# A change to a kernel

A Trainium2 kernel in raw Bass. Each change is traced through the code before it is run; then its result is given, and at the end why.

## The inputs

From the reference program:

~~~python
D_MODEL = 1024
BATCH = 1
SEQ = 256
DEPTH = 1
DEC_BATCH = 8
DEC_SEQ = 8
PAST_LEN = 2048
PAGE_SIZE = 128
MIX_WIDTH = D_MODEL
A_WIDTH = MIX_WIDTH // 2
A_HEADS = 4
A_HEAD_DIM = A_WIDTH // A_HEADS
CHUNK = 128
B_WIDTH = MIX_WIDTH - A_WIDTH
SSD_HEAD_DIM = 64
SSD_HEADS = B_WIDTH // SSD_HEAD_DIM
SSD_GROUPS = 2
HEADS_PER_GROUP = SSD_HEADS // SSD_GROUPS
SSD_STATE = 128
CONV_K = 4
CONV_DIM = B_WIDTH + 2 * SSD_GROUPS * SSD_STATE
IN_DIM = 2 * A_WIDTH + B_WIDTH + CONV_DIM + SSD_HEADS
N_EXPERTS = 32
TOP_K = 4
D_FF = D_MODEL
SWIGLU_LIMIT = 7.0
SWIGLU_ALPHA = 1.702
EXPERT_BLOCK = 128
EPS = 1e-6
kernel_name = 'hymba_gmlp_ssd_moe_adaln_step'
~~~

The reference program's inputs, by name, type and shape:

~~~text
x_prompt: float32 [1, 256, 1024]
x_sample: float32 [8, 8, 1024]
c_prompt: float32 [1, 1024]
c_sample: float32 [8, 1024]
state_ssm: float32 [1, 8, 8, 64, 128]
state_conv: float32 [1, 8, 3, 1024]
w_ada: float32 [1, 1024, 6144]
b_ada: float32 [1, 6144]
g_mix: float32 [1, 1024]
w_in: float32 [1, 1024, 2568]
g_v_a: float32 [1, 512]
w_spatial: float32 [1, 4, 128, 128]
b_spatial: float32 [1, 4, 128]
g_out_a: float32 [1, 512]
conv_w: float32 [1, 4, 1024]
conv_b: float32 [1, 1024]
dt_bias: float32 [1, 8]
a_log: float32 [1, 8]
d_skip: float32 [1, 8]
g_out_b: float32 [1, 512]
w_out: float32 [1, 1024, 1024]
g_ffn: float32 [1, 1024]
w_router: float32 [1, 1024, 32]
b_router: float32 [1, 32]
w_gate: float32 [1, 32, 1024, 1024]
b_gate: float32 [1, 32, 1024]
w_up: float32 [1, 32, 1024, 1024]
b_up: float32 [1, 32, 1024]
w_down: float32 [1, 32, 1024, 1024]
b_down: float32 [1, 32, 1024]
g_final: float32 [1024]
~~~

## The kernel

This version passes the check below. Parts that the changes do not touch are left out, as marked.

~~~python
from contextlib import ExitStack
import numpy as np
import concourse.bass as bass
from concourse import mybir
ALU = mybir.AluOpType
ACT = mybir.ActivationFunctionType
AX = mybir.AxisListType
F32 = mybir.dt.float32
I32 = mybir.dt.int32
U32 = mybir.dt.uint32
P = 128
D = 1024
KC = D // P
# ... lines 14 to 16 left out
TS = NSEQ * SL
T = TP + TS
# ... lines 19 to 45 left out
LOAD = CHUNKS * D
# ... lines 47 to 50 left out
PAIRS = NE // 2
# ... lines 52 to 86 left out
    out, at = {}, 0
# ... lines 88 to 91 left out
VEC, VECW = layout([("c", KC * (1 + NSEQ)), ("b_ada", 48), ("g_mix", KC), ("g_ffn", KC), ("g_final", KC),
# ... lines 93 to 97 left out
CON, CONW = layout([("ones", P), ("ident", P), ("upto", P), ("after", P), ("before", P),
                    ("upto_s", TS), ("after_s", TS), ("seq", NSEQ), ("rep", TS), ("iota", WIDE), ("thr", PASSES), ("eidx", P),
                    ("inv", NE), ("inv2", 2 * NE), ("tie", NE), ("tie_col", 1), ("gather32", NE)])
CONF = CON["upto"][0]
def constants():
# ... lines 103 to 105 left out
    def put(name, a):
        at = CON[name][0]
        out[:a.shape[0], at:at + a.shape[1]] = a
    ks, ms = k[:TS], m[:, :TS]
    same = ks // SL == ms // SL
    put("upto", (k <= m).astype(np.float32))
    put("after", (k > m).astype(np.float32))
    put("ident", (k == m).astype(np.float32))
    put("ones", np.ones((P, P), np.float32))
# ... lines 115 to 123 left out
    for half in range(2):
        at = CON["inv2"][0]
# ... lines 126 to 144 left out
VB = (2, 4, 5)
ZB = (2, 4, 5)
UB = (5, 2, 3)
LB = (6, 0)
GB = 1
YB = (3, 3, 6)
SPATIAL = (1, 7, 6)
CATB_B = (0, 1, 6)
CATB_A = (7, 3, 0)
STATEB = (5, 2, 0, 1)
HALF_SEQ = NSEQ // 2
# ... lines 156 to 162 stand in the diff
    def __call__(self, ins):
        self.count = self.count + 1
        self.n += 1
        ins.then_inc(self.sem, 1)
        self.eng.wait_ge(self.sem, self.count)
def wait(eng, sem, count):
    if not (isinstance(count, int) and count <= 0):
        eng.wait_ge(sem, count)
def turns(engine_loop, body):
    even = max(UNEVEN) // UNROLL + 1
    for i in range(even):
# ... lines 174 to 177 left out
def further_pairs(engine, there, begin, body, again):
    with engine.If(there(engine, 0) == 1):
        begin()
        body(0)
        with engine.If(there(engine, 1) == 1):
            with engine.Fori(1, MORE_PAIRS) as i:
                with engine.If(there(engine, i) == 1):
                    body(i)
        again()
def build(nc, d, out):
    with ExitStack() as ctx:
        arena = ctx.enter_context(nc.sbuf_tensor("arena", [P, ARENA], F32))
        used = [0]
        def view(at, shape, rows=P):
            n = int(np.prod(shape))
            ap = arena[0:rows, at:at + n]
# ... lines 194 to 207 left out
        row, row_at = sb([ROWW])
        assert row_at == extra_at + LOAD - AW and ROW["g_v"] == (0, AW)
        extra = view(extra_at, [LOAD])
        con, _ = sb([CONW])
        xT, _ = sb([KC, T])
# ... lines 213 to 220 left out
        cat, cat_at = sb([NT, D])
        htok = cat[:, 0:2]
        htok_s = view(cat_at + 2 * D, [AW])
# ... lines 224 to 231 left out
        rstd = tiny([T])
        rtok = tiny([NT])
        eps = tiny([1])
# ... lines 235 to 255 left out
        at = moe_at
# ... lines 257 to 259 left out
        for name, shape in [("X", [D]), ("g", [D]), ("s", [D]), ("y", [D]), ("selT", [T]), ("selw", [NT, 2 * CAP]),
# ... lines 261 to 317 left out
        y_sq = view(ring_at + spare[0] * LOAD, [KC, T])
        y_fin = view(ring_at + spare[1] * LOAD, [KC, T])
        ps = ctx.enter_context(nc.psum_tensor("ps", [P, 8, 512], F32))
        block_sems = {}
        def sem(name):
            if name not in block_sems:
                block_sems[name] = ctx.enter_context(nc.semaphore(name))
            return block_sems[name]
        def vc(name, shape=None, rows=P):
            a, w = VEC[name]
            ap = vec[0:rows, a:a + w]
            return ap if shape is None else ap.rearrange("p (a b) -> p a b", a=shape)
        def cn(name, rows=P, width=None):
            a, w = CON[name]
            return con[0:rows, a:a + (width or w)]
        def rw(name, rows=P):
            a, w = ROW[name]
            return row[0:rows, a:a + w]
        def wide(ap, axis, n):
            shape = list(ap.shape)
            ap = ap.unsqueeze(axis)
            shape.insert(axis, n)
            return ap.to_broadcast(shape)
        conv_w = vc("conv_w", TAPS)
        conv_b = vc("conv_b")
        b_in, b_down = vc("b_in"), vc("b_down")
        bada = vc("b_ada", 6)
        w_router = vc("w_router", KC)
        w_dt = vec[:, VEC["w_dt"][0]:VEC["w_dt"][0] + (KC - 1) * H + 32]
        w_sp = vc("w_sp", AH)
        prev = vc("prev", KC * NSEQ)
# ... lines 349 to 352 left out
        def line_seq(m, first, n):
            return line[:, m, SEQ0:CONVW].rearrange("p (b w) -> p b w", w=PAD + SL)[:, :, first:first + n]
# ... lines 355 to 360 left out
        x_sq, meansq, var_ready, root_ready, xn_ready = (sem(n) for n in ("x_sq", "meansq", "var_ready", "root_ready", "xn_ready"))
# ... lines 362 to 389 left out
            sem(n) for n in ("soft_in", "soft_out", "place_mm", "oh_ready", "more_mm", "more_ready",
                             "place_read", "more_read", "flag_ready"))
        tables_read = sem("tables_read")
        sel_ready, selw_ready, pick_ready, x_mm, x_ready = (
            sem(n) for n in ("sel_ready", "selw_ready", "pick_ready", "x_mm", "x_ready"))
        g_ready, sig_ready, act_ready, a_tr, actT_ready, y_ready, selT_tr, selT_ready, comb_mm, comb_added = (
            sem(n) for n in ("g_ready", "sig_ready", "act_ready", "a_tr", "actT_ready", "y_ready", "selT_tr", "selT_ready",
                             "comb_mm", "comb_added"))
        half_mm, act_half, a_tr_half, actT_half, down_half, half_copied = (
            sem(n) for n in ("half_mm", "act_half", "a_tr_half", "actT_half", "down_half", "half_copied"))
        x2_ready, xs2_ready, f_sq, root_done, yfin = (
# ... lines 401 to 407 stand in the diff
        w_front = d["w_front"]
        w_exp = d["w_exp"]
        def split_landed(k):
            return front_landed[k - SPLIT]
        def split_count(q, k):
            return 16 * (len(range(k - SPLIT, NF, FS)) + q - (PAIRS - UNROLL) + 1)
        def pair_slots(i, j):
            at = i if isinstance(i, int) else STEADY
            return [exp_slot((at * UNROLL + j) * PER + k) for k in range(PER)]
        def pair_loads(i, j):
            if isinstance(i, int):
# ... lines 419 to 423 left out
        def chunk(slot, kk):
            return room(slot)[:, kk * D:(kk + 1) * D]
        def exp_source(k, e):
            return w_exp[bass.ds(e(k % 2), 1), k // 2].rearrange("e p n -> p (e n)")
        def there(eng, i):
# ... lines 429 to 433 left out
        yT = out["yT"].rearrange("(c p) t -> p c t", p=P)
        block = ctx.enter_context(nc.Block())
        @block.sync
        def _(sp):
            sp.dma_start(xT, d["xT"].rearrange("(c p) t -> p c t", p=P)).then_inc(ld_x, 16)
            sp.dma_start(vec[:, 0:VECF], d["vec"][:, 0:VECF]).then_inc(ld_first, 16)
            sp.dma_start(con[:, 0:CONF], d["con"][:, 0:CONF]).then_inc(ld_first, 16)
# ... lines 441 to 448 left out
            def load_split(k, e, slots):
                w = [exp_source(k + s, e) for s in range(2)]
                for part in range(2):
                    c = slice(part * LOAD // 2, (part + 1) * LOAD // 2)
# ... lines 453 to 455 left out
            for u in range(NF):
# ... lines 457 to 459 left out
                if u == FIRST["xbc"] + 1:
                    sp.dma_start(con[:, CONF:], d["con"][:, CONF:]).then_inc(ld_con, 16)
# ... lines 462 to 544 left out
                es = [sp.value_load(expert_i[0:1, bass.ds(at, 1)], min_val=0, max_val=NE - 1) for at in listed(sp, i)]
                for k in range(PER):
                    if isinstance(i, int) and i == 0 and k < RING:
                        sp.wait_ge(exp_used, PAIRS * PER)
                    else:
                        behind = RING if k >= RING or isinstance(i, int) else (PER - RING if k < PER - RING else PER)
                        sp.wait_ge(exp_used, i * PER + (PAIRS * PER + k - behind + 1))
                    load_unit(k, lambda s: es[s], SLOT[k % RING])
            def store_y(first, last, count):
                sp.wait_ge(yfin, count)
                sp.dma_start(yT[:, first:last], y_fin[:, first:last]).then_inc(st_y, 16)
            def stored():
# ... lines 557 to 566 stand in the diff
            sp.wait_ge(st_conv, 16)
        @block.tensor
        def _(pe):
            def mm(o, l, r, start=True, stop=True):
                return pe.matmul(o, l, r, start=start, stop=stop, skip_group_check=True)
            def landed(u):
                pe.wait_ge(front_landed[u % FS], 16 * (u // FS + 1))
            def unit(u, c=2):
                return front[:, u % FS, :].rearrange("p (c n) -> p c n", c=c)
            def keep_warm(bank, n):
                for _ in range(n):
                    mm(ps[:, bank, 0:256], cn("ones"), con[:, 0:256])
            def mean_square(bank):
                for k in range(KC):
                    last = mm(ps[:, bank, 0:T], cn("ones"), sq[:, k, :], k == 0, k == KC - 1)
                last.then_inc(meansq, 1)
# ... lines 583 to 595 left out
            def ada_turn(n, s, bank):
                pe.wait_ge(adat_ready, n + 1)
                for c in range(0, AW, P):
                    last = pe.transpose(ps[:, bank, c:c + P], adat[:, n % 2, c:c + P], cn("ident"))
# ... lines 600 to 649 left out
            mm(ps[0:TS, 2, 64:64 + AH], cn("rep", SL), vc("b_sp")[0:SL, :]).then_inc(rep_mm, 1)
            def project(name, t, bank):
                t0, n = TILES[t]
                for k in range(KC):
# ... lines 654 to 659 left out
                    else:
                        for q in range(2):
                            c = slice(q * 256, (q + 1) * 256)
# ... lines 663 to 698 left out
            def turn_cat(t, bank, first, done):
                n = TILES[t][1]
                for m in range(4):
                    last = pe.transpose(ps[:, bank, m * P:m * P + n], cat[0:n, t, (first + m) * P:(first + m + 1) * P],
                                        cn("ident", n, n))
                last.then_inc(done, 1)
            def add_states(b):
                if b >= 2:
                    pe.wait_ge(sn_copied, 2 * (b - 1))
                for g in range(G):
                    for half in range(2):
                        rows = slice(half * TS // 2, (half + 1) * TS // 2)
                        last = mm(ps[:, STATEB[2 * (b % 2) + half], g * 256:(g + 1) * 256],
                                  bmask[rows, g, half * HALF_SEQ + b, :], xw_sample[rows, g * 256:(g + 1) * 256])
                last.then_inc(sn_mm, 1)
            pe.wait_ge(xbc_ready, KC)
            for t, (t0, n) in enumerate(TILES):
# ... lines 716 to 719 left out
                for m in range(4):
                    pe.transpose(ps[0:n, x_bank, m * P:(m + 1) * P], xbcT[:, m, t0:t0 + n], cn("ident"))
                for g in range(G):
                    last = pe.transpose(ps[0:n, b_bank, g * P:(g + 1) * P], xbcT[:, 4 + g, t0:t0 + n], cn("ident"))
# ... lines 724 to 731 left out
            mm(ps[:, 3, 6 * H:7 * H], cn("ones"), dta[:, 1, :])
            mm(ps[:, 3, 64:64 + NSEQ * H].rearrange("p (b h) -> p b h", b=NSEQ), cn("ones", TS), dseq[0:TS]).then_inc(decay_mm, 1)
# ... lines 734 to 799 left out
            def turn_token(t, k, src):
                n = TILES[t][1]
                if t < 2:
                    return pe.transpose(ps[:, HTOK[t] + k // 4, (k % 4) * P:(k % 4 + 1) * P], src, cn("ident"))
                dst = ps[k // 4 * n:k // 4 * n + n, HTOK[t], (k % 4) * P:(k % 4 + 1) * P]
                return pe.transpose(dst, src, cn("ident")) if k < 4 else mm(dst, src, cn("ident"))
            def shift_terms():
# ... lines 807 to 811 left out
                for k in range(KC):
                    turn_token(0, k, ada[:, SH_F, k, 0:1].to_broadcast([P, P]))
# ... lines 814 to 821 left out
            for m in range(KC):
# ... lines 823 to 843 left out
                if m == 6:
                    pe.wait_ge(logT_ready, 1)
                    logits_by_token(rstd)
# ... lines 847 to 866 left out
            for t, (t0, n) in enumerate(TILES):
                for c in range(0, P, n):
                    for j in (0, KC - 1):
                        last = mm(ps[c:c + n, 4, t:t + 1], sq[:, j, t0:t0 + n], cn("ones", P, 1), (t, j) == (0, 0), j > 0)
            last.then_inc(meansq, 1)
# ... lines 872 to 878 left out
            for t, (t0, n) in enumerate(TILES):
                for s in range(t + 1):
                    for c in range(0, P, n):
                        last = mm(ps[c:c + n, 4, t * NE:(t + 1) * NE], cn("before" if s == t else "ones", n if s == t else P, n),
                                  picked[0:TILES[s][1], s, :], s == 0, s == t)
            for t, (t0, n) in enumerate(TILES):
                last = mm(ps[:, 4, NT * NE:(NT + 1) * NE], cn("ones", n), picked[0:n, t, :], t == 0, t == NT - 1)
# ... lines 886 to 889 left out
            def gather(q):
# ... lines 891 to 898 left out
                for k in range(KC // 2):
                    for h in range(2):
                        rows = slice(h * TS, (h + 1) * TS)
                        last = mm(ps[:, 6 + h, k * P:(k + 1) * P], htok_s[rows, k * P:(k + 1) * P],
                                  moe["sel"][rows, 2, :], False, True)
                last.then_inc(x_mm, 1)
            def turn_act():
                for k in range(KC):
                    last = pe.transpose(ps[:, k // 4, (k % 4) * P:(k % 4 + 1) * P], A[:, k, :], cn("ident"))
                last.then_inc(a_tr, 1)
            def tiles_of(widths):
                wa = widths[0]
                tile_w = CAP if wa == CAP else NARROW
                return wa, [(slice(at, at + tile_w), 0 if at < wa else 1) for at in range(0, P, tile_w)]
# ... lines 913 to 916 left out
            def down_part(p, slots, widths, ks, quarter=None, bank=None):
                wa, tiles = tiles_of(widths)
                r = slice(0, 2) if quarter is None else slice(quarter, quarter + 1)
                w = [room(slots[2 * p + s]).rearrange("p (r k n) -> p r k n", r=2, k=KC) for s in range(2)]
                for k in ks:
                    for c, s in tiles:
                        if bank is None:
                            o = ps[c, 4 + p, :].rearrange("p (r n) -> p r n", r=2)[:, r]
                        else:
                            o = ps[c, bank, 0:D // 4].rearrange("p (r n) -> p r n", r=1)
# ... lines 927 to 952 left out
            def product(m, bank, rows, loads, slots, biases, widths=(CAP, CAP), between=None, half_done=None, q=None, lead=False):
# ... lines 954 to 957 left out
                for p in range(KC // CHUNKS):
# ... lines 959 to 966 left out
                    for at, (kk, half) in enumerate(order):
# ... lines 968 to 970 left out
                        for c, s in tiles:
                            last = mm(ps[c, bank + half, :], rows[:, CHUNKS * p + kk, c], w[s][kk][:, half * AW:(half + 1) * AW],
# ... lines 973 to 985 left out
            def turn_sel(q):
                pe.wait_ge(selw_ready, q + 1)
                for t, (t0, r) in enumerate(TILES):
                    last = pe.transpose(ps[:, 7, t0:t0 + r], moe["selw"][0:r, t, :], cn("ident", r, r))
                last.then_inc(selT_tr, 1)
            def pair(q, slots, loads, serial=False):
                first = isinstance(q, int) and q == 0
# ... lines 993 to 995 left out
                if first:
# ... lines 997 to 1002 left out
                if not first:
# ... lines 1004 to 1006 left out
                product(0, 0, X, loads[0:PER // 3], slots[0:PER // 3], (0, 1) if first else (0, 1, 2, 3), w,
                        (lambda: pe.wait_ge(x_ready, 1)) if first else None, lead=first)
                if first:
                    turn_table()
                product(1, 2, X, loads[PER // 3:2 * PER // 3], slots[PER // 3:2 * PER // 3], (2, 3) if first else (), w,
                        sort_table if first else None, q=q if split else None)
# ... lines 1013 to 1018 left out
                if not serial and not first:
# ... lines 1020 to 1026 left out
                down(loads[2 * PER // 3:PER], slots[2 * PER // 3:PER], w, later_middle, q if split else None, first)
            def last_down_bias():
                mm(ps[:, 4, :], moe["pick"][0:NE, :], b_down[0:NE, :], True, False)
                for quarter, bank in ((0, 5), (1, 6)):
                    c = slice(quarter * D // 4, (quarter + 1) * D // 4)
                    mm(ps[:, bank, 0:D // 4], moe["pick"][NE:2 * NE, :], b_down[NE:2 * NE, c], True, False)
            def last_pair(slots, loads):
# ... lines 1034 to 1042 left out
                def turn_half(h):
# ... lines 1044 to 1047 left out
                    for k in range(4 * h, 4 * h + 4):
                        last = pe.transpose(ps[:, h, (k % 4) * P:(k % 4 + 1) * P], A[:, k, :], cn("ident"))
# ... lines 1050 to 1060 left out
                down_part(0, slots, w, range(KC // 2, KC), 0)
                down_rest_landed(0, q)
                down_part(0, slots, w, range(KC), 1)
                down_landed(1, loads, slots)
                down_part(1, slots, w, range(KC), 0, 5).then_inc(down_half, 1)
                pe.wait_ge(selT_ready, q + 1)
                pe.wait_ge(half_copied, 2)
                combine_last((0, 1, 2, 3))
                down_rest_landed(1, q)
                down_part(1, slots, w, range(KC), 1, 6)
                pe.wait_ge(half_copied, 3)
                combine_last((4, 5))
# ... lines 1073 to 1083 stand in the diff
                pe.wait_ge(perm_ready, 1)
                mm(ps[:, 5, P:P + NE], cn("eidx", NE), perm[0:NE, :])
                mm(ps[0:NE, 5, 0:1], perm[0:NE, :], count[0:NE, :])
                pe.wait_ge(table_ready, 1)
                for t, (t0, n) in enumerate(TILES):
                    last = pe.transpose(ps[0:2 * NE, 4, t0:t0 + n], table[0:n, :, t], cn("ident", n, n))
                last.then_inc(tableT_mm, 1)
            def sort_table():
                pe.wait_ge(tableT_ready, 1)
                for t, (t0, n) in enumerate(TILES):
                    for c in range(0, P, n):
                        last = mm(ps[c:c + n, 4, 2 * NE * t:2 * NE * (t + 1)], tableT[0:2 * NE, t0:t0 + n], perm2[0:2 * NE, :])
# ... lines 1096 to 1098 left out
                for p in range(1, nf):
                    last = mm(ps[0:NE, 5, 8 + p:8 + nf], cn("ones", NE, NE), flag[0:NE, 0:nf - p], False, p == nf - 1)
                last.then_inc(place_mm, 1)
            def further_blocks():
                pe.wait_ge(oh_ready, 1)
                pe.wait_ge(comb_added, KC)
                for q, (l, r) in enumerate([(cn("eidx", NE), oh), (cn("ones", NE), ohb), (cn("ones", NE), oh)]):
# ... lines 1106 to 1110 left out
            def pe_turn(i):
                for j in range(UNROLL):
                    loads, slots = pair_loads(i, j), pair_slots(i, j)
                    if isinstance(i, int) and i * UNROLL + j == LAST:
                        last_pair(slots, loads)
                    else:
                        pair(i * UNROLL + j, slots, loads)
            turns(pe.Fori, pe_turn)
            final_sums(0)
            pe.wait_ge(more_ready, 1)
            def more_pair(i):
                loads = [i * (32 if k % RING < PER - RING else 16) +
# ... lines 1123 to 1129 stand in the diff
            step = Steps(act, act_steps)
            def root(k, ap):
                act.wait_ge(var_ready, k)
                A(ap, ap, ACT.Sqrt).then_inc(root_ready, 1)
            def modulate(k, shift):
                act.wait_ge(gain_ready, k)
                for m in range(KC):
                    act.wait_ge(xn_ready, 2 * (k - 1) + m // 4 + 1)
                    A(hT[:, m, 0:TP], hT[:, m, 0:TP], ACT.Identity, bias=ada[:, shift, m, 0:1],
                      scale=gain[:, m, 0:1]).then_inc(hp_ready, 1)
            act.wait_ge(ld_first, 32)
            act.wait_ge(c_zero, 1)
            A(csil[:, :, 0:9], vc("c", KC), ACT.Silu).then_inc(c_ready, 1)
            root(1, rstd)
            def copy_ada(n, bank):
# ... lines 1145 to 1147 left out
                A(adat[:, n % 2, :], ps[:, bank, :], ACT.Copy).then_inc(adat_ready, 1)
# ... lines 1149 to 1166 left out
            for i in range(KC):
                m = (i + 4) % KC
                act.wait_ge(xbc_mm, i + 1)
                A(line[:, m, PAD:SEQ0], ps[:, XBC[i], 0:TP], ACT.Copy)
                A(line_seq(m, PAD, SL), ps[:, XBC[i], TP:T].rearrange("p (b w) -> p b w", w=SL), ACT.Copy).then_inc(xbc_line, 1)
# ... lines 1172 to 1174 left out
                A(cacc[:, i % 2, :], line[:, m, 0:CONVN], ACT.Identity, bias=conv_b[:, m:m + 1],
                  scale=conv_w[:, 0, m:m + 1]).then_inc(conv_begun, 1)
# ... lines 1177 to 1179 left out
            A(dtT, ps[:, 3, 0:T], ACT.Copy).then_inc(dtT_ready, 1)
# ... lines 1181 to 1186 left out
            A(dte, dte, ACT.Exp, scale=-1.0).then_inc(dt_exp, 1)
            act.wait_ge(dt_one, 1)
            A(dtx, dtu, ACT.Ln).then_inc(dt_ln, 1)
            def square_x1(m):
                act.wait_ge(x1_ready, m + 1)
                A(xg[:, m, 0:TP], xT[:, m, 0:TP], ACT.Copy, scale=gain[:, m, 0:1]).then_inc(hp_ready, 1)
                A(sq[:, m, :], xT[:, m, :], ACT.Square).then_inc(x1_sq, 1)
            copy_ada(2, 7)
            for t, (t0, n) in enumerate(TILES):
                x_bank, b_bank = XB[t]
                act.wait_ge(xb_tr, t + 1)
                A(xs[0:n, t, :], ps[0:n, x_bank, :], ACT.Copy)
                A(btok[0:n, t, :], ps[0:n, b_bank, 0:G * P], ACT.Copy).then_inc(xb_tok, 1)
# ... lines 1200 to 1228 left out
            A(st0, ps[:, 7, :], ACT.Copy).then_inc(st0_ready, 1)
# ... lines 1230 to 1254 left out
            def copy_states(b):
                act.wait_ge(sn_mm, b + 1)
                for half in range(2):
                    if b:
                        act.wait_ge(sn_added, 2 * (b - 1) + half + 1)
                    A(snew[:, half, :], ps[:, STATEB[2 * (b % 2) + half], :], ACT.Copy).then_inc(sn_copied, 1)
            def copy_shift():
                act.wait_ge(logit_mm, 1)
                A(rstd[:, 0:TP], ps[:, 7, 0:1].to_broadcast([P, TP]), ACT.Copy)
                A(rstd[:, TP:T].rearrange("p (b j) -> p b j", b=NSEQ), wide(ps[:, 7, 1:1 + NSEQ], 2, SL), ACT.Copy).then_inc(logT_ready, 1)
                act.wait_ge(h_tr, 1)
                for t in range(2):
                    A(htok[:, t, :].rearrange("p (a b) -> p a b", a=2), ps[:, HTOK[0]:HTOK[0] + 2, :], ACT.Copy)
                A(htok_s, ps[:, HTOK[2], :], ACT.Copy).then_inc(htok_ready, 1)
# ... lines 1269 to 1275 left out
            A(logT, ps[:, 7, 0:T], ACT.Copy).then_inc(logT_ready, 1)
# ... lines 1277 to 1279 left out
            def from_banks(bank, name, done):
                A(moe[name].rearrange("p (a b) -> p a b", a=2), ps[:, bank:bank + 2, :], ACT.Copy).then_inc(done, 1)
# ... lines 1282 to 1284 left out
            def sigmoid(q):
                act.wait_ge(g_ready, q + 1)
                A(moe["s"], moe["g"], ACT.Sigmoid, scale=ALPHA).then_inc(sig_ready, 1)
# ... lines 1288 to 1290 left out
            def copy_sel(q):
                act.wait_ge(selT_tr, q + 1)
                A(moe["selT"], ps[:, 7, 0:T], ACT.Copy).then_inc(selT_ready, 1)
# ... lines 1294 to 1297 left out
            A(moe["X"][:, 0:AW], ps[:, 6, :], ACT.Copy).then_inc(half_copied, 1)
            A(moe["X"][:, AW:D], ps[:, 7, :], ACT.Copy).then_inc(x_ready, 1)
# ... lines 1300 to 1310 left out
            def last_copies():
                q = LAST
                for h in range(2):
                    if h == 0:
                        act.wait_ge(a_tr, q + 1)
                    else:
                        act.wait_ge(a_tr_half, 1)
                    A(moe["g"][:, h * AW:(h + 1) * AW], ps[:, h, :], ACT.Copy).then_inc(actT_half if h == 0 else actT_ready, 1)
                copy_sel(q)
                A(rstd[:, 0:1], eps, ACT.Sqrt)
                act.wait_ge(exp_used, q * PER + PER - 2)
                A(moe["y"][:, 0:AW], ps[:, 4, :], ACT.Copy).then_inc(half_copied, 1)
                act.wait_ge(down_half, 1)
# ... lines 1324 to 1329 stand in the diff
                for m in range(q, q + 2):
                    act.wait_ge(x2_ready, m + 1)
# ... lines 1332 to 1348 stand in the diff
                    copy(i + PAIRS)
            further_pairs(act, there, lambda: None, more_pair, lambda: squares(1))
        @block.vector
        def _(dve):
            V = nc.vector
            step = Steps(dve, dve_steps)
            def tt(o, a, b, op):
                return V.tensor_tensor(o, a, b, op)
            def inverse_root(k, o, src, n):
                V.tensor_scalar(o, src, 1.0 / n, EPS, ALU.mult, ALU.add).then_inc(var_ready, 1)
                dve.wait_ge(root_ready, k)
                step(V.reciprocal(o, o))
            def ada_rows(s, bank):
# ... lines 1362 to 1364 left out
                for h in range(2):
                    part = ada[:, s, 4 * h:4 * h + 4]
                    ins = tt(part, turned_sums[:, 0, h], wide(bada[:, s, 4 * h:4 * h + 4], 2, 9), ALU.add)
# ... lines 1368 to 1373 left out
            def gains(k, s, g):
                dve.wait_ge(ada_ready, {SC_M: 2, SC_F: 5}[s])
                V.scalar_tensor_tensor(gain, ada[:, s], 1.0, wide(vc(g), 2, 9), ALU.add, ALU.mult).then_inc(gain_ready, 1)
# ... lines 1377 to 1379 left out
            def modulate_sample(k, s):
                for q in (0, 4):
                    h = by_seq(hT[:, q:q + 4])
                    dve.wait_ge(xn_ready, 2 * (k - 1) + q // 4 + 1)
                    step(tt(h, h, wide(gain[:, q:q + 4, 1:9], 3, SL), ALU.mult))
                    tt(h, h, wide(ada[:, s, q:q + 4, 1:9], 3, SL), ALU.add).then_inc(hs_ready, 1)
            def normed(k, bank):
                dve.wait_ge(meansq, k)
                inverse_root({1: 1, 2: 5}[k], rstd, ps[:, bank, 0:T], D)
                for q in (0, 4):
                    tt(hT[:, q:q + 4], xT[:, q:q + 4], wide(rstd, 1, 4), ALU.mult).then_inc(xn_ready, 1)
            V.memset(eps, EPS)
            V.memset(csil, 0.0).then_inc(c_zero, 1)
            dve.wait_ge(ld_x, 16)
            tt(sq, xT, xT, ALU.mult).then_inc(x_sq, 1)
# ... lines 1395 to 1413 left out
            step(tt(dtx[:, 0:2, :], ps[:, 3, 320:320 + 2 * H].rearrange("p (t h) -> p t h", t=2), wide(rw("dt_bias"), 1, 2), ALU.add))
# ... lines 1415 to 1426 left out
            step(V.scalar_tensor_tensor(dta, dt, -1.0, wide(ea, 1, NT), ALU.mult, ALU.mult))
            tt(dseq[0:TS], wide(dta[0:TS, 2, :], 1, NSEQ), wide(cn("seq", TS), 2, H), ALU.mult).then_inc(dta_ready, 1)
            dve.wait_ge(dta_ready, 1)
            def decay_sel(i):
# ... lines 1431 to 1434 left out
                tt(sel_l[0:n, :, 0:n], wide(after(t), 1, H), wide(dta[0:n, t, :], 2, n), ALU.mult).then_inc(sl_ready, 1)
            def scores(i):
# ... lines 1437 to 1441 left out
                tt(gm[0:n, :, 0:n], ps[0:n, GB, 0:G * P].rearrange("p (g l) -> p g l", g=G)[:, :, 0:n], wide(upto(t), 1, G),
# ... lines 1443 to 1447 left out
                for g in range(G):
                    ins = tt(mdec[0:n, 4 * g:4 * g + 4, 0:n], Lx[0:n, 4 * g:4 * g + 4, 0:n], wide(gm[0:n, g, 0:n], 1, 4), ALU.mult)
# ... lines 1450 to 1452 left out
            def weight_x(t):
                n = TILES[t][1]
                tt(heads(xdt[0:n, t, :]), heads(xs[0:n, t, :]), wide(dt[0:n, t, :], 2, HD), ALU.mult).then_inc(xdt_ready, 1)
            def decay_x(t):
                n = TILES[t][1]
                tt(heads(xw_prompt[:, t, :] if t < 2 else xw_sample[0:TS]), heads(xdt[0:n, t, :]), wide(dec[0:n, 2 * t * H:(2 * t + 1) * H], 2, HD),
                   ALU.mult).then_inc(xw_ready, 1)
            def y_sum(i):
# ... lines 1461 to 1464 left out
                dst = cat[0:n, t, AW:D]
                if t:
                    step(tt(heads(xs[0:n, t, :]), heads(ps[0:n, 7 if t == 2 else 3, :]),
                            wide(dec[0:n, (2 * t + 1) * H:(2 * t + 2) * H], 2, HD), ALU.mult))
                    step(tt(dst, dst, xs[0:n, t, :], ALU.add))
                tt(dst, dst, ps[0:n, YB[i], :], ALU.add).then_inc(y_read, 1)
            def gate_b(t):
                n = TILES[t][1]
                dve.wait_ge(z_silu, t + 1)
                dst = cat[0:n, t, AW:D]
                tt(dst, dst, zs[0:n, t, :], ALU.mult).then_inc(gb_ready, 1)
            def add_bias(t):
                n = TILES[t][1]
                dve.wait_ge(s_mm, t + 1)
                tt(cat[0:n, t, 0:AW].rearrange("p (h e) -> p h e", h=AH), ps[0:n, SPATIAL[t], :].rearrange("p (h e) -> p h e", h=AH),
                   wide(bsp[0:n, t, :], 2, P), ALU.add).then_inc(s_read, 1)
# ... lines 1481 to 1485 left out
            def turned(t, bank, first, tr, count, done):
                t0, n = TILES[t]
                dve.wait_ge(tr, count)
                tt(catT[:, first:first + 4, t0:t0 + n], ps[:, bank, :].rearrange("p (m l) -> p m l", m=4)[:, :, 0:n],
                   wide(vc("g_cat")[:, first:first + 4], 2, n), ALU.mult).then_inc(done, 1)
            both = slice(0, 2)
# ... lines 1492 to 1498 left out
            def v_norm():
                dve.wait_ge(root_ready, 2)
                step(V.reciprocal(ssv, ssv))
                for rows, ts, n in ((P, both, 2), (TS, slice(2, 3), 1)):
                    v4 = vg[0:rows, ts].rearrange("p t (h e) -> p (t h) e", h=AH)
                    step(tt(v4, v4, wide(ssv[0:rows, ts].rearrange("p t h -> p (t h)"), 2, P), ALU.mult))
                    ins = tt(vg[0:rows, ts], vg[0:rows, ts], wide(rw("g_v", rows), 1, n), ALU.mult)
# ... lines 1506 to 1510 left out
            step(tt(w_sp, w_sp, wide(cn("upto"), 1, AH), ALU.mult))
            for h in range(AH):
                tt(wblk[0:TS, h, :].rearrange("p (b j) -> p b j", b=NSEQ), wide(ps[0:TS, 2, h * SL:(h + 1) * SL], 1, NSEQ),
                   cn("upto_s", TS).rearrange("p (b j) -> p b j", b=NSEQ), ALU.mult)
            for t in range(2):
                V.tensor_copy(bsp[:, t, :], vc("b_sp"))
# ... lines 1517 to 1536 left out
            step(tt(heads(st1), heads(st0), wide(dec[:, 6 * H:7 * H], 2, HD), ALU.mult))
# ... lines 1538 to 1569 left out
            def residual(m, src, gate, done):
                step(V.scalar_tensor_tensor(xT[:, m, 0:TP], src[:, 0:TP], ada[:, gate, m, 0:1], xT[:, m, 0:TP], ALU.mult, ALU.add))
                step(tt(tmp64.rearrange("p (b j) -> p b j", b=NSEQ), src[:, TP:T].rearrange("p (b j) -> p b j", b=NSEQ),
                        wide(ada[:, gate, m, 1:9], 2, SL), ALU.mult))
                tt(xT[:, m, TP:T], xT[:, m, TP:T], tmp64, ALU.add).then_inc(done, 1)
# ... lines 1575 to 1590 left out
            V.tensor_copy(htok_s.rearrange("p (k b j) -> p k b j", k=KC, b=NSEQ), wide(ada[:, SH_F, :, 1:9], 3, SL))
            for m in range(KC):
# ... lines 1593 to 1595 left out
                tt(xg[:, m, TP:T].rearrange("p (b j) -> p b j", b=NSEQ), xT[:, m, TP:T].rearrange("p (b j) -> p b j", b=NSEQ),
                   wide(gain[:, m, 1:9], 2, SL), ALU.mult).then_inc(hs_ready, 1)
                if m >= 2:
                    add_squares(m - 1)
                if m == 6:
                    dve.wait_ge(router_mm, 1)
                    tt(logit, by_tile(ps[:, 7, 0:NT * NE]), wide(rw("b_router"), 1, NT), ALU.add).then_inc(tables_read, 1)
            dve.wait_ge(meansq, 2)
            V.tensor_scalar(rtok, ps[:, 4, 0:NT], 1.0 / D, EPS, ALU.mult, ALU.add).then_inc(var_ready, 1)
            dve.wait_ge(root_ready, 5)
            step(V.reciprocal(rtok, rtok))
# ... lines 1607 to 1619 left out
            tt(topw[:, :, 0:TOPK], top[:, :, 0:TOPK], top[:, :, 0:1].to_broadcast([P, NT, TOPK]), ALU.subtract).then_inc(soft_in, 1)
            for t in range(NT):
                ins = tt(onehot[:, t * TOPK:(t + 1) * TOPK, :], wide(cn("iota", P, NE), 1, TOPK),
                         wide(topf[:, t, 0:TOPK], 2, NE), ALU.is_equal)
# ... lines 1624 to 1651 left out
            def pick_bias(widths, source, places):
                for s, at, n in columns(widths):
                    ins = V.tensor_copy(moe["pick"][:, at:at + n], source[:, bass.ds(places(s), 1)].to_broadcast([P, n]))
# ... lines 1655 to 1674 left out
            def activate_last():
# ... lines 1676 to 1682 left out
                gated(tt(by_seq(acc), by_seq(acc), wide(ada[:, GT_F, :, 1:9], 3, SL), ALU.mult))
                gated(tt(by_seq(xT), by_seq(xT), by_seq(acc), ALU.add))
                dve.wait_ge(sig_ready, q + 1)
                step(tt(g, g, s, ALU.mult))
                for h in range(2):
# ... lines 1688 to 1692 left out
                    gated(V.tensor_scalar(sh, ps[:, 2 + h, :], LIMIT, -LIMIT, ALU.min, ALU.max))
                    V.scalar_tensor_tensor(gh, sh, 1.0, gh, ALU.add, ALU.mult).then_inc(act_half if h == 0 else act_ready, 1)
            def prompt_chunk(m, src):
                return V.scalar_tensor_tensor(xT[:, m, 0:TP], src, ada[:, GT_F, m, 0:1], xT[:, m, 0:TP], ALU.mult, ALU.add)
            def add_last():
                for q in range(0, KC, 2):
                    for m in range(q, q + 2):
                        dve.wait_ge(comb_mm, LAST * KC + m + 1)
                        prompt_chunk(m, ps[:, m, 0:TP]).then_inc(x2_ready, 1)
                    held = acc[:, q:q + 2, TP:T].rearrange("p c (b j) -> p c b j", b=NSEQ)
                    tt(held, ps[:, q:q + 2, TP:T].rearrange("p c (b j) -> p c b j", b=NSEQ),
# ... lines 1704 to 1722 stand in the diff
            norm_token(2)
            pick_bias(caps(0), cn("gather32"), lambda s: s)
            counts = ps[:, 4, NT * NE:(NT + 1) * NE]
            V.scalar_tensor_tensor(keys, counts, float(NE), cn("tie"), ALU.mult, ALU.add)
            step(tt(above, counts, cn("gather32"), ALU.mult))
            step(V.tensor_reduce(count, above, AX.X, ALU.add))
            step(V.scalar_tensor_tensor(key, count, float(NE), cn("tie_col"), ALU.mult, ALU.add))
            step(V.tensor_scalar(above, keys, key, None, ALU.is_gt))
            step(V.tensor_reduce(ordinal, above, AX.X, ALU.add))
            V.tensor_scalar(perm2, cn("inv2"), ordinal, None, ALU.is_equal)
            V.tensor_scalar(perm, cn("inv"), ordinal, None, ALU.is_equal).then_inc(perm_ready, 1)
            dve.wait_ge(soft_out, 1)
            step(V.tensor_reduce(den, topw[:, :, 0:TOPK], AX.X, ALU.add))
            step(V.reciprocal(den, den))
            step(tt(topw[:, :, 0:TOPK], topw[:, :, 0:TOPK], wide(den, 2, TOPK), ALU.mult))
            for t in range(NT):
                ins = tt(onew[:, t * TOPK:(t + 1) * TOPK, :], onehot[:, t * TOPK:(t + 1) * TOPK, :],
                         wide(topw[:, t, 0:TOPK], 2, NE), ALU.mult)
# ... lines 1741 to 1746 left out
            V.tensor_tensor(flag[0:NE, :], ps[0:NE, 5, 0:1].to_broadcast([NE, PASSES]), cn("thr", NE), ALU.is_gt).then_inc(flag_ready, 1)
# ... lines 1748 to 1756 left out
            def block_marks():
# ... lines 1758 to 1764 left out
                tt(ohb[0:NE], oh[0:NE], wide(cn("thr", NE), 2, LW), ALU.mult).then_inc(oh_ready, 1)
# ... lines 1766 to 1780 left out
            def dve_turn(i):
                nonlocal start
                for j in range(UNROLL):
                    q = i * UNROLL + j
                    first, last = isinstance(q, int) and q == 0, isinstance(q, int) and q == PAIRS - 1
                    step.count, step.n = start + j * OWN + i * (UNROLL * OWN), 0
                    if first:
# ... lines 1788 to 1797 left out
                    if first:
# ... lines 1799 to 1802 left out
                    if first:
                        block_marks()
                    if not first:
# ... lines 1806 to 1819 left out
            def more_pair(i):
                q = i + PAIRS
                step.count, step.n = begun + i * EACH, 0
                dve.wait_ge(comb_mm, q * KC)
                select_further(i)
                es = listed(dve, i)
                select_weighted((CAP, CAP), of_more, lambda s, t, r: wgt_s[0:r, bass.ds(es[s], 1), t:t + 1].rearrange("p e t -> p (e t)"))
                pick_bias((CAP, CAP), perm, lambda s: es[s])
                activate_gate(q)
                activate_up(q)
                for m in range(KC):
                    dve.wait_ge(comb_mm, q * KC + (m + 1))
                    residual(m, ps[:, (2, 3, 6)[m % 3], 0:T], GT_F, comb_added)
# ... lines 1833 to 1839 stand in the diff
        def _(pool):
            Q = nc.gpsimd
            step = Steps(pool, pool_steps)
            step(Q.memset(line[:, :, 0:PAD], 0.0))
            step(Q.memset(cmask, 0.0))
            pool.wait_ge(ld_vec, 16)
            for m in range(KC):
                ins = Q.tensor_copy(line_seq(m, 0, PAD), prev[:, m * NSEQ:(m + 1) * NSEQ, :])
            ins.then_inc(line_ready, 1)
            pool.wait_ge(xbc_line, KC)
            step(Q.tensor_copy(cnew[:, :, 0:PAD], line[:, :, TP:TP + PAD]))
            for m in range(KC):
                ins = Q.tensor_copy(cnew[:, m, PAD:].rearrange("p (b w) -> p b w", w=PAD), line_seq(m, SL, PAD))
            ins.then_inc(cnew_ready, 1)
            pool.wait_ge(xbc_ready, KC)
            for g in range(G):
                diag = cmask[:, g, :].rearrange("p (b w) -> p b w", w=TS + SL)[:, :, 0:SL]
                ins = Q.tensor_copy(diag, xbcT[:, 6 + g, TP:T].rearrange("p (b w) -> p b w", w=SL))
# ... lines 1858 to 1861 left out
            for t, (t0, n) in enumerate(TILES):
                Q.tensor_tensor(cat[0:n, t, AW:D].rearrange("p (h e) -> p h e", h=H),
                                xs[0:n, t, :].rearrange("p (h e) -> p h e", h=H),
                                wide(rw("d_skip", n), 2, HD), ALU.mult).then_inc(skip_ready, 1)
            for g in range(G):
                ins = Q.tensor_tensor(bmask[0:TS, g], wide(btok[0:TS, 2, g * P:(g + 1) * P], 1, NSEQ),
                                      wide(cn("seq", TS), 2, P), ALU.mult)
            ins.then_inc(bmask_ready, 1)
            pool.wait_ge(y_mm, 1)
            pool.wait_ge(decays, 1)
            pool.wait_ge(v_ready, 1)
            s0h = s0T.rearrange("p b (h e) -> p (b h) e", e=HD)
            for c in range(0, NSEQ * H, 2 * H):
                ins = Q.tensor_tensor(s0h[:, c:c + 2 * H], s0h[:, c:c + 2 * H], wide(dec[:, 64 + c:64 + c + 2 * H], 2, HD), ALU.mult)
            step(ins)
            for b in range(HALF_SEQ):
                for half in range(2):
# ... lines 1879 to 1891 stand in the diff
            pool.wait_ge(st_conv, 16)
def kernel(**inputs):
    import concourse.bacc as bacc
    from concourse.bass_utils import run_bass_kernel_spmd
    a = {k: np.asarray(v) for k, v in inputs.items()}
    def feat(x):
        x = x.reshape(-1, x.shape[-1] // P, P)
        return x
    def chunk_first(x):
        return feat(x).transpose(2, 1, 0).reshape(P, -1)
    def row_first(x):
        return feat(x).transpose(2, 0, 1).reshape(P, -1)
    x = np.concatenate([a["x_prompt"].reshape(-1, D), a["x_sample"].reshape(-1, D)])
    c = np.concatenate([a["c_prompt"], a["c_sample"]])
    b_sp = a["b_spatial"][0].T
    parts = {
        "c": chunk_first(c), "b_ada": row_first(a["b_ada"]), "g_mix": row_first(a["g_mix"]), "g_ffn": row_first(a["g_ffn"]),
        "g_final": row_first(a["g_final"][None]),
# ... lines 1910 to 1916 left out
        "prev": chunk_first(a["state_conv"][0].reshape(NSEQ * PAD, D)),
    }
    vec = np.concatenate([parts[n] for n in VEC], axis=1)
    row = np.concatenate([a[n].reshape(1, -1) for n in ("g_v_a", "dt_bias", "a_log", "d_skip", "b_router")], axis=1)
    def unit(w, c, columns):
        return feat(w.T).transpose(2, 1, 0)[:, c, columns].reshape(P, UNIT)
    def front_unit(m, j):
        two, four = slice(2 * j, 2 * j + 2), slice(4 * j, 4 * j + 4)
        if m.startswith("ada"):
            s = int(m[3:])
            return unit(a["w_ada"][0], two, slice(s * D, (s + 1) * D))
        if m == "xbc":
            return unit(a["w_in"][0], two, slice(3 * AW, 3 * AW + D))
        if m in ("u", "v", "z"):
            at = ("u", "v", "z").index(m) * AW
            return unit(a["w_in"][0], four, slice(at, at + AW))
        at = (2 * j + 4) % KC
        return unit(a["w_out"][0], slice(at, at + 2), slice(0, D))
    w_exp = np.stack([a[n][0] for n in ("w_gate", "w_up")], axis=1)
    w_exp = w_exp.reshape(NE, PER // 3, CHUNKS, P, D).transpose(0, 1, 3, 2, 4).reshape(NE, PER // 3, P, LOAD)
    w_down = a["w_down"][0].reshape(NE, KC, P, 2, 2, D // 4).transpose(0, 3, 2, 4, 1, 5).reshape(NE, 2, P, LOAD)
    w_exp = np.concatenate([w_exp, w_down], axis=1)
    arrays = {
        "xT": x.T, "vec": vec, "row": row, "con": constants(),
# ... lines 1941 to 1946 left out
    shapes = {"yT": (D, T), "convT": (D, PAD * (1 + NSEQ)), "v": (TS, AW), "ssmpT": (P, AW), "ssmsT": (P, NSEQ, AW)}
# ... lines 1948 to 1952 left out
    return (
        np.ascontiguousarray(y[:TP]).reshape(1, TP, D),
        np.ascontiguousarray(y[TP:]).reshape(NSEQ, SL, D),
        np.ascontiguousarray(r["out_ssmpT"].T).reshape(1, 1, H, HD, P),
        np.ascontiguousarray(conv[:PAD]).reshape(1, 1, PAD, D),
        np.ascontiguousarray(r["out_ssmsT"].transpose(1, 2, 0)).reshape(1, NSEQ, H, HD, P),
        np.ascontiguousarray(conv[PAD:]).reshape(1, NSEQ, PAD, D),
        np.ascontiguousarray(r["out_v"]).reshape(1, NSEQ, SL, AW),
    )
~~~

## The check

Each version is built for the chip and then run in the instruction-level simulator with its race detector on. The run must end, and the outputs must be finite and agree with the reference within bounds. A version can fail by a data race, a semaphore race, a deadlock, NaN or inf, wrong values, a read of memory that it has not written, or a refusal by the build. The simulator fills memory that was never written with NaN and refuses most reads of bytes that still belong to an earlier tile.

## Change 1, to the kernel above

~~~diff
--- before.py
+++ after.py
@@ -156,7 +156,7 @@
 OUTB = (6, 4)
 HTOK = (2, 0, 5)
 TURNED = (1, 0, 2)
-POOL_Y = 3
+TOKENS = T // 4
 class Steps:
     def __init__(self, eng, sem):
         self.eng, self.sem, self.count, self.n = eng, sem, 0, 0
@@ -401,7 +401,7 @@
             sem(n) for n in ("x2_ready", "xs2_ready", "f_sq", "root_done", "yfin"))
         fold_steps, more_added = sem("fold_steps"), sem("more_added")
         lead_landed = sem("lead_landed")
-        rstd_ready, yfin_pool, sq_sums = (sem(n) for n in ("rstd_ready", "yfin_pool", "sq_sums"))
+        rstd_ready, y_gained = (sem(n) for n in ("rstd_ready", "y_gained"))
         st_early, st_conv, st_ssms, st_y = (sem(n) for n in ("st_early", "st_conv", "st_ssms", "st_y"))
         cnew_ready = sem("cnew_ready")
         dve_steps, act_steps, pool_steps = sem("dve_steps"), sem("act_steps"), sem("pool_steps")
@@ -557,10 +557,10 @@
                 sp.wait_ge(st_y, 16 * (KC // 2))
             def store_again():
                 for q in range(0, KC, 2):
-                    store_y(q, q + 2, KC - POOL_Y + q + 2)
+                    store_y(q, q + 2, KC // 2 + q + 2)
                 sp.wait_ge(st_y, 2 * 16 * (KC // 2))
-            for first, last in ((POOL_Y, 5), (5, 7), (7, KC)):
-                store_y(first, last, last - POOL_Y)
+            for q in (0, 4):
+                store_y(q, q + 2, q // 2 + 1)
             sp.wait_ge(more_ready, 1)
             further_pairs(sp, there, stored, more_loads, store_again)
             stored()
@@ -1073,11 +1073,17 @@
                 pe.wait_ge(y_ready, q + 1)
                 combine_last((6, 7))
             def final_sums(r):
-                pe.wait_ge(sq_sums, r + 1)
-                mm(ps[:, 0, 0:T], cn("ones"), y_sq[:, 0, :], True, False)
-                for m in range(4, KC):
+                for m in range(KC):
                     pe.wait_ge(f_sq, 4 * r + m // 2 + 1)
-                    last = mm(ps[:, 0, 0:T], cn("ones"), y_sq[:, m, :], False, m == KC - 1)
+                    for g in range(4):
+                        last = mm(ps[32 * g:32 * g + 32, 0, 0:TOKENS], cn("ones", P, 32), y_sq[:, m, g * TOKENS:(g + 1) * TOKENS],
+                                  m == 0, m == KC - 1)
+                last.then_inc(meansq, 1)
+                pe.wait_ge(rstd_ready, r + 1)
+                for g in range(4):
+                    rows = slice(32 * g, 32 * g + 32)
+                    one = con[rows, CON["ident"][0] + 32 * g:CON["ident"][0] + 32 * g + 1].to_broadcast([32, P])
+                    last = mm(ps[:, 1, g * TOKENS:(g + 1) * TOKENS], one, rstd[rows, 0:TOKENS])
                 last.then_inc(meansq, 1)
             nf = PASSES
             def turn_table():
@@ -1123,7 +1129,7 @@
                          16 * (sum(exp_slot(n) == SLOT[k % RING] for n in range(PAIRS * PER)) + k // RING + 1) for k in range(PER)]
                 pair(i + PAIRS, [SLOT[k % RING] for k in range(PER)], loads, True)
                 combine(i + PAIRS)
-            further_pairs(pe, there, lambda: pe.wait_ge(yfin, KC - POOL_Y), more_pair, lambda: final_sums(1))
+            further_pairs(pe, there, lambda: pe.wait_ge(yfin, KC // 2), more_pair, lambda: final_sums(1))
         @block.scalar
         def _(act):
             A = nc.scalar.activation
@@ -1324,6 +1330,8 @@
                 A(moe["y"][:, AW:AW + 256], ps[:, 5, 0:256], ACT.Copy).then_inc(half_copied, 1)
                 squares_of(0)
                 squares_of(2)
+                gained(0)
+                gained(2)
                 act.wait_ge(exp_used, q * PER + PER)
                 A(moe["y"][:, AW + 256:D], ps[:, 6, 0:256], ACT.Copy).then_inc(y_ready, 1)
             def squares_of(q):
@@ -1332,17 +1340,24 @@
                     A(y_sq[:, m, 0:TP], xT[:, m, 0:TP], ACT.Square)
                 act.wait_ge(xs2_ready, q // 2 + 1)
                 A(y_sq[:, q:q + 2, TP:T], xT[:, q:q + 2, TP:T], ACT.Square).then_inc(f_sq, 1)
+            def gained(q):
+                for m in range(q, q + 2):
+                    last = A(y_fin[:, m, :], xT[:, m, :], ACT.Copy, scale=vc("g_final")[:, m:m + 1])
+                last.then_inc(y_gained, 1)
             turns(act.Fori, act_turn)
             def squares(r):
                 for q in range(0 if r else 4, KC, 2):
                     if r:
                         act.wait_ge(more_added, 1)
                     squares_of(q)
-                act.wait_ge(meansq, r + 3)
-                A(rstd, ps[:, 0, 0:T], ACT.Sqrt, bias=eps, scale=1.0 / D).then_inc(root_done, 1)
+                act.wait_ge(meansq, 3 + 2 * r)
+                A(rstd[:, 0:TOKENS], ps[:, 0, 0:TOKENS], ACT.Sqrt, bias=eps, scale=1.0 / D).then_inc(root_done, 1)
             squares(0)
-            act.wait_ge(yfin_pool, 1)
-            act.dma_start(yT[:, 0:POOL_Y], y_fin[:, 0:POOL_Y]).then_inc(st_y, 16)
+            gained(4)
+            gained(6)
+            for q in (2, 6):
+                act.wait_ge(yfin, q // 2 + 1)
+                act.dma_start(yT[:, q:q + 2], y_fin[:, q:q + 2]).then_inc(st_y, 16)
             act.wait_ge(more_ready, 1)
             def more_pair(i):
                 for copy in (copy_x, sigmoid, copy_act, copy_sel, copy_y):
@@ -1704,19 +1719,18 @@
                        wide(ada[:, GT_F, q:q + 2, 1:9], 3, SL), ALU.mult).then_inc(comb_added, 2)
                     dve.wait_ge(comb_added, LAST * KC + q + 2)
                     tt(xT[:, q:q + 2, TP:T], xT[:, q:q + 2, TP:T], acc[:, q:q + 2, TP:T], ALU.add).then_inc(xs2_ready, 1)
-                    if q == 2:
-                        sum_squares(0)
-            def sum_squares(r):
-                dve.wait_ge(f_sq, 4 * r + 2)
-                gated(tt(y_sq[:, 0:2], y_sq[:, 0:2], y_sq[:, 2:4], ALU.add))
-                tt(y_sq[:, 0], y_sq[:, 0], y_sq[:, 1], ALU.add).then_inc(sq_sums, 1)
             def final_norm(r):
                 dve.wait_ge(root_done, r + 1)
-                V.reciprocal(rstd, rstd).then_inc(rstd_ready, 1)
-                dve.wait_ge(rstd_ready, r + 1)
-                for m in range(0 if r else POOL_Y, KC):
-                    V.scalar_tensor_tensor(y_fin[:, m, :], xT[:, m, :], vc("g_final")[:, m:m + 1], rstd, ALU.mult,
-                                           ALU.mult).then_inc(yfin, 1)
+                V.reciprocal(rstd[:, 0:TOKENS], rstd[:, 0:TOKENS]).then_inc(rstd_ready, 1)
+                dve.wait_ge(meansq, 3 + 1 + 2 * r)
+                if r == 0:
+                    for q in range(0, KC, 2):
+                        dve.wait_ge(y_gained, q // 2 + 1)
+                        tt(y_fin[:, q:q + 2], y_fin[:, q:q + 2], wide(ps[:, 1, 0:T], 1, 2), ALU.mult).then_inc(yfin, 1)
+                else:
+                    for m in range(KC):
+                        V.scalar_tensor_tensor(y_fin[:, m, :], xT[:, m, :], vc("g_final")[:, m:m + 1], ps[:, 1, 0:T], ALU.mult,
+                                               ALU.mult).then_inc(yfin, 1)
             gated = Steps(dve, fold_steps)
             OWN = 2
             select(caps(0), of(rank, 0))
@@ -1833,7 +1847,6 @@
                 assert step.n == EACH
             def norm_again():
                 V.memset(mark, 0.0).then_inc(more_added, 1)
-                sum_squares(1)
                 final_norm(1)
             further_pairs(dve, there, lambda: None, more_pair, norm_again)
         @block.gpsimd
@@ -1879,13 +1892,6 @@
                     pool.wait_ge(sn_copied, 2 * b + half + 1)
                     at = half * HALF_SEQ + b
                     Q.tensor_tensor(s0T[:, at, :], s0T[:, at, :], snew[:, half, :], ALU.add).then_inc(sn_added, 1)
-            pool.wait_ge(x2_ready, POOL_Y)
-            pool.wait_ge(xs2_ready, 2)
-            for m in range(POOL_Y):
-                ins = Q.tensor_scalar(y_fin[:, m, :], xT[:, m, :], vc("g_final")[:, m:m + 1], None, ALU.mult)
-            step(ins)
-            pool.wait_ge(rstd_ready, 1)
-            Q.tensor_tensor(y_fin[:, 0:POOL_Y], y_fin[:, 0:POOL_Y], wide(rstd, 1, POOL_Y), ALU.mult).then_inc(yfin_pool, 1)
             pool.wait_ge(st_ssms, 16 * NSEQ // 2)
             pool.wait_ge(st_early, 32)
             pool.wait_ge(st_early, 32)
~~~

### Trace

1. The hunks, in order.
 - Constants: `POOL_Y` goes, `TOKENS = T // 4` comes.
 - Semaphores: `yfin_pool` and `sq_sums` go, `y_gained` comes.
 - SP: stores of `y_fin` chunks at q = 0 and 4 with new `yfin` counts; `store_again` counts change.
 - PE `final_sums`: sums split over four column groups in bank 0; a second set of four matmuls spreads `rstd` into bank 1; a second `meansq` increment.
 - PE `further_pairs`: waits `yfin` at `KC // 2`.
 - ACT: `gained` writes `y_fin` and increments `y_gained`; the root covers `rstd[:, 0:TOKENS]`; ACT stores q = 2 and 6.
 - DVE: `sum_squares` goes; `final_norm` multiplies by `ps[:, 1, 0:T]`.
 - Pool: its share of the final scaling goes.

2. Sizes. The inputs give TP = 256 and TS = 8 * 8 = 64, so T = 320, TOKENS = 80 and KC = 8. Four groups of 80 cover 320 exactly. Bank 0 holds 80 fp32 columns and bank 1 holds 320, both under 512.

3. `yfin` and `st_y`. In round 0 DVE runs q = 0, 2, 4, 6, one increment each, so `yfin` ends at 4. SP waits `q // 2 + 1`, which is 1 and 3; ACT waits 2 and 4. Each wait names the chunk pair just written. The four stores give `st_y` = 64, which matches `16 * (KC // 2)`. Round 1 adds eight increments; `KC // 2 + q + 2` is 6, 8, 10, 12, the last chunk of each pair. Four more stores give 128. The counts agree, and PE's wait for 4 covers the whole first round.

4. `meansq`. The two earlier norms leave it at 2. `final_sums(0)` makes it 3 and 4, `final_sums(1)` 5 and 6. ACT waits `3 + 2 * r`, that is 3 and 5; DVE waits `3 + 1 + 2 * r`, that is 4 and 6. All increments come from PE. Can the second increment come before ACT has used the first? It stands behind `pe.wait_ge(rstd_ready, r + 1)`, which follows DVE's reciprocal, which follows `root_done`. The chain is ordered.

5. Is there a cycle? ACT squares, PE sums, ACT roots, DVE inverts, PE spreads, DVE multiplies. In `last_copies`, `squares_of(2)` needs `x2_ready` 4, which comes from `combine_last((0, 1, 2, 3))`; PE reaches that after `half_copied` 2, which ACT issues above `squares_of(0)`. `gained(0)` and `gained(2)` wait for nothing new. DVE's `add_last` no longer waits on `f_sq`. DVE needs `y_gained` 3 and 4, which ACT issues after `squares(0)`, before its own wait on `yfin`. No cycle is visible.

6. `y_fin` writes. `gained(0)` follows `squares_of(2)`, so x2_ready is at least 4 and xs2_ready at least 2; the removed Pool block wrote the same ring room after only 3 and 2. `xT[:, m, :]` is complete by those waits. The room is `ring_at + spare[1] * LOAD`; how `spare` is chosen is left out, but the view is unchanged. DVE's in-place multiply waits `y_gained` at `q // 2 + 1`, incremented on the second of each two activations; ScalarE's queue is strict FIFO by the Trainium skill's PSUM page. The multiply reads one SBUF and one PSUM input, which is legal on VectorE.

7. First half of `final_sums`. For m = 0, PE waits `f_sq` 1; for m = 3, `f_sq` 2; for m = 7, `f_sq` 4. ACT increments once per pair of chunks, so every `y_sq` row exists. Could bank 0 still be read by DVE? `squares_of(0)` waits `xs2_ready` 1, and that follows both `prompt_chunk` reads and the `held` read of banks 0 and 1. Bank 0 is free.
 Each group writes `ps[32 * g:32 * g + 32, 0, 0:TOKENS]` with `m == 0` as start. Does g = 1's start clear g = 0's bits? The Trainium skill's PSUM page gives the zero region as bank times written quadrants, and each group has its own quadrant. All four use K = 128, so these are column tiles on disjoint partitions, which may share a bank. This half is sound.

8. The root and inverse. ACT reads `ps[:, 0, 0:TOKENS]` over 128 partitions, all four quadrants written. Row 32g + r of `rstd[:, 0:80]` then holds the tokens of group g, the same in all 32 rows. The earlier `A(rstd[:, 0:1], eps, ACT.Sqrt)` is covered by ACT's wait for `meansq` 3: PE makes that increment after waiting for `f_sq`, which ACT increments behind that activation.

9. Second half, values. `one` is `con[rows, ident column 32 * g]` broadcast to [32, 128]. That column is 1 at row 32g and 0 elsewhere, so the product places `rstd[32g, :]` on all 128 partitions at columns 80g to 80g + 79. The value is right, and the four outputs together fill `ps[:, 1, 0:T]`. Operands start at 0, 32, 64, 96, which are allowed tile positions.

10. Second half, placement. Do these four matmuls touch the PSUM in a permitted way? For g = 0 the stationary and moving operands start at partition 0 with 32 rows; for g = 1 at 32, g = 2 at 64, g = 3 at 96. They are therefore four different row tiles. Each writes `ps[:, 1, g * TOKENS:(g + 1) * TOKENS]`, all 128 partitions of one bank. No wait stands between them: the loop holds only the `mm`, and the increment is on the last.
 The Trainium skill's tensor-engine page says matmuls on distinct row groups run concurrently, starting about 4 ns apart, while each streams 80 columns. The PSUM page says different row tiles cannot access the same bank at the same time, that software must order them, and that writes from different row tiles of one tiling mode into one bank × quadrant raise the collision at 4 or more fp32 columns. Here each writes 80.
 Do disjoint columns excuse it? The rule is by bank and quadrant, not by address. Does the queue order excuse it? Start order is kept, but the streams overlap. It stays open and is a fault.

11. A comparison with neighbouring row-tiled code. `add_states` splits rows into two halves and writes `STATEB[2 * (b % 2) + half]`, different banks. The sample gather writes `ps[:, 6 + h, ...]`, one bank per half. `last_down_bias` uses bank 4 for rows 0 to 31 and banks 5 and 6 for rows 32 to 63. In each of these three places each row tile has its own bank; the new loop does not.

12. Remaining places. Pool loses its block and the waits inside it; its next wait, `st_ssms`, does not depend on it. `rstd_ready` is now waited by PE only. In round 1, DVE reads bank 1 after `meansq` 6, and the first round's reads ended before `yfin` 4, which PE awaited. `y_sq` in round 1 is written after `more_added`. No second fault appears.

13. Weighing. Counts, chains and values hold. The one fault is step 10: four row tiles write PSUM bank 1 with nothing ordering them, on the unconditional path through `final_sums(0)`. Whether the simulator models concurrency between row tiles is the uncertainty; if it does not, the result is right and the version passes. The forecast is a PSUM bank conflict between the spreading matmuls.

Verdict before the run: it fails with a data race (chance of passing: 30 in 100).

### Result

The version failed with a data race.

~~~text
PsumBankConflict: PSUM bank conflict (core 0): PE WRITE(ps) and the earlier PE WRITE(ps) both use PSUM bank 1, partitions 0-31, and nothing orders them: the earlier instruction is PE instruction #3457 and engine PE is only synchronized with PE instructions through #3456. PSUM collision: two Tensor Engine matmuls from different row tiles (stationary operands at SBUF partitions 0 and 32, tiling mode 32x128) write the same PSUM bank quadrant (partitions 0-127 and 0-127) without ordering. The PE array runs different row tiles of one tiling mode concurrently; on trn2 this is NRT error 1004 (PSUM_COLLISION) at 4 or more fp32 columns per matmul and silently wrong sums at 1-2 columns.
Prior Instruction I-4433 :  PE Matmult wait:S[rstd_ready]>=1 out=[dt.float32@ps_set+512:[[4096, 128], [1, 80]]] in=[dt.float32@arena_set+54688:[[57040, 32], [1, 80]], dt.float32@arena_set+39296:[[57040, 32], [0, 128]]] start_tensor_calc=True stop_tensor_calc=True tile_size=(32, 128) tile_position=(0, 0) 
Current Instruction I-4434 :  PE Matmult out=[dt.float32@ps_set+592:[[4096, 128], [1, 80]]] in=[dt.float32@arena_set+1879968:[[57040, 32], [1, 80]], dt.float32@arena_set+1864608:[[57040, 32], [0, 128]]] start_tensor_calc=True stop_tensor_calc=True tile_size=(32, 128) tile_position=(32, 0) 
~~~

## Trying a fix

Step 10 found this fault. I-4433 at `tile_position=(0, 0)` and I-4434 at `(32, 0)` are the g = 0 and g = 1 spreading matmuls into bank 1; `rows` makes their row tiles. Spanning all 128 partitions with both operands removes the row tiling and keeps the single-bank result.

~~~diff
--- before.py
+++ after.py
@@ -1082,7 +1082,6 @@
                 pe.wait_ge(rstd_ready, r + 1)
                 for g in range(4):
-                    rows = slice(32 * g, 32 * g + 32)
-                    one = con[rows, CON["ident"][0] + 32 * g:CON["ident"][0] + 32 * g + 1].to_broadcast([32, P])
-                    last = mm(ps[:, 1, g * TOKENS:(g + 1) * TOKENS], one, rstd[rows, 0:TOKENS])
+                    one = con[:, CON["ident"][0] + 32 * g:CON["ident"][0] + 32 * g + 1].to_broadcast([P, P])
+                    last = mm(ps[:, 1, g * TOKENS:(g + 1) * TOKENS], one, rstd[:, 0:TOKENS])
                 last.then_inc(meansq, 1)
             nf = PASSES
~~~

Each matmul now uses the whole array, so queue order suffices. Identity column `32 * g` is zero outside row `32 * g`, so the product is still that row of `rstd`. The other rows are finite, written by the root and the reciprocal. Each start clears bits, not the neighbours' finished columns. Semaphore counts are unchanged. What remains is a later fault that this one hid, such as the reuse of `y_fin`'s ring room; a pass is likely. Chance of passing: 88 in 100.

The patched version passed the check.

The pass confirms that whole-array matmuls into bank 1 clear the conflict and keep the outputs within bounds; the patched version was not run on a chip. The patch cures the fault: queue order is enough once no row tiles differ. It gives up the overlap of the four spreading matmuls and keeps the rest of the change. The feared reuse of `y_fin`'s ring room raised no message. No other printed place needs mending.

## Why change 1 failed

The rule goes by bank and quadrant, not by column: TensorE writes from different row tiles of one tiling mode into the same one need ordering beyond the queue's. The message and the Trainium skill's PSUM page both state it. Before the change, `final_sums` used all 128 columns of `cn("ones")` as its stationary operand, so the sums of all 320 tokens, and `rstd` with them, came out on every partition and no spreading was needed. A chip would meet the fault: at 80 fp32 columns per matmul, above the 4 named there, both give error 1004. No chip run is shown.

The trace in hindsight. The trace's forecast was right, and step 10 decided it. The result settles the doubt left in step 13: the race detector does not take queue order as ordering row tiles of one tiling mode that write one bank and quadrant. Steps 6 and 12 lean partly on left-out lines, for the choice of `spare` and the Pool context; the patched version passed with those parts of the change in place.

To carry over. When matmuls are cut to row slices of their operands, of 32 or of 64 partitions, check that slices in different row tiles of one tiling mode do not write one PSUM bank in the same quadrants without ordering, even at disjoint columns.
